# A change to a kernel

A Trainium2 kernel in Tile for eight cores. Each change is traced through the code before it is run; then its result is given, and at the end why.

## The inputs

From the reference program:

~~~python
D_MODEL = 1024
BATCH = 1
SEQ = 512
DEPTH = 1
HEAD_DIM = 64
N_HEADS_SB = 8
N_HEADS_FOX = 8
D_SB = N_HEADS_SB * HEAD_DIM
D_FOX = N_HEADS_FOX * HEAD_DIM
D_FF = 2816
CONV_WIDTH = 3
Q_BLOCK = 128
LN_EPS = 1e-5
DEEPNORM_ALPHA = (2.0 * DEPTH) ** 0.25
DEEPNORM_BETA = (8.0 * DEPTH) ** -0.25
FORGET_BIAS_MEAN = 3.0
SPLIT_SIZES = (D_SB, D_SB, D_SB, D_FOX, D_FOX, D_FOX, N_HEADS_FOX, D_MODEL, D_MODEL)
SPLIT_POINTS = tuple(int(v) for v in np.cumsum(SPLIT_SIZES)[:-1])
N_IN = int(sum(SPLIT_SIZES))
kernel_name = 'hybrid_stickbreak_fox_convglu_deepnorm'
_drawn_inputs = setup_float32
def setup_float32(seed: int = 0) -> dict:
    key = jax.random.key(0)
    ks = jax.random.split(key, 16)
    f32 = jnp.float32
    x = jax.random.normal(ks[0], (BATCH, SEQ, D_MODEL), f32)
    col_scale = np.ones((N_IN,), np.float32)
    bounds = (0,) + SPLIT_POINTS + (N_IN,)
    for idx in (2, 5):
        col_scale[bounds[idx]:bounds[idx + 1]] = DEEPNORM_BETA
    bias_offset = np.zeros((N_IN,), np.float32)
    bias_offset[bounds[6]:bounds[7]] = FORGET_BIAS_MEAN
    w_in = jax.random.normal(ks[1], (DEPTH, D_MODEL, N_IN), f32) * D_MODEL ** -0.5 * jnp.asarray(col_scale)
    b_in = 0.02 * jax.random.normal(ks[2], (DEPTH, N_IN), f32) + jnp.asarray(bias_offset)
    w_proj_sb = jax.random.normal(ks[3], (DEPTH, D_SB, D_MODEL), f32) * D_SB ** -0.5 * DEEPNORM_BETA
    w_proj_fox = jax.random.normal(ks[4], (DEPTH, D_FOX, D_MODEL), f32) * D_FOX ** -0.5 * DEEPNORM_BETA
    w_out = jax.random.normal(ks[5], (DEPTH, D_MODEL, D_MODEL), f32) * D_MODEL ** -0.5 * DEEPNORM_BETA
    ln1_g = 1.0 + 0.02 * jax.random.normal(ks[6], (DEPTH, D_MODEL), f32)
    ln1_b = 0.02 * jax.random.normal(ks[7], (DEPTH, D_MODEL), f32)
    w_up = jax.random.normal(ks[8], (DEPTH, D_MODEL, 2 * D_FF), f32) * D_MODEL ** -0.5
    w_conv = jax.random.normal(ks[9], (DEPTH, CONV_WIDTH, D_FF), f32) * CONV_WIDTH ** -0.5
    b_conv = 0.02 * jax.random.normal(ks[10], (DEPTH, D_FF), f32)
    w_down = jax.random.normal(ks[11], (DEPTH, D_FF, D_MODEL), f32) * D_FF ** -0.5 * DEEPNORM_BETA
    ln2_g = 1.0 + 0.02 * jax.random.normal(ks[12], (DEPTH, D_MODEL), f32)
    ln2_b = 0.02 * jax.random.normal(ks[13], (DEPTH, D_MODEL), f32)
    return {'x': x, 'w_in': w_in, 'b_in': b_in, 'w_proj_sb': w_proj_sb,
            'w_proj_fox': w_proj_fox, 'w_out': w_out, 'ln1_g': ln1_g, 'ln1_b': ln1_b,
            'w_up': w_up, 'w_conv': w_conv, 'b_conv': b_conv, 'w_down': w_down,
            'ln2_g': ln2_g, 'ln2_b': ln2_b}
def setup_float32(seed=0):
    import zlib
    import numpy as np
    out = dict(_drawn_inputs(seed))
    spreads = {}
    factors = {'ln1_b': 2.741, 'b_conv': 8.0, 'ln2_g': 2.892, 'ln2_b': 2.747}
    for name, (base, spread) in spreads.items():
        noise = np.random.default_rng([zlib.crc32(name.encode()), seed]).standard_normal(out[name].shape)
        drawn = base * np.exp(spread * noise) if base else spread * noise
        out[name] = __import__('jax').numpy.asarray(drawn.astype(out[name].dtype))
    for name, factor in factors.items():
        out[name] = (out[name] * factor).astype(out[name].dtype)
    return out
def setup_inputs():
    return {k: jnp.asarray(v).astype(jnp.bfloat16) for k, v in setup_float32(0).items()}
~~~

## The kernel

This version passes the check below.

~~~python
from concourse import mybir
import concourse.bass as bass
from concourse.libnrt import PhysicalAddress, get_dma_mask_from_physical, logical_to_physical_core_id
from contextlib import ExitStack
G8 = [list(range(8))]
ALPHA = 2.0 ** 0.25
EPS = 1e-5
NEG = -1e30
BF = mybir.dt.bfloat16
F32 = mybir.dt.float32
ACTF = mybir.ActivationFunctionType
ALU = mybir.AluOpType
ENG = mybir.EngineType
FW = [128, 128, 96]
CORES = ("core_a", "core_b", "hbm")
def input_shard_spec():
    return {"w_conv": (None, None, CORES), "b_conv": (None, CORES)}
def kernel(tc, ins, outs):
    nc = tc.nc
    x, out = ins["x"][0], outs[0][0]
    w_in, b_in = ins["w_in"][0], ins["b_in"]
    with (
        tc.sbuf_pool(name="sb", bufs=1) as sb,
        tc.psum_pool(name="ps", bufs=1) as pp,
        tc.manual_schedule(engines={ENG.PE, ENG.DVE, ENG.Activation, ENG.SP}),
        ExitStack() as ctx,
    ):
        def ps(bank, shape=(128, 512), dt=F32):
            return pp.tile(list(shape), dt, tag=f"b{bank}", name=f"ps{bank}")
        def wcols(p, base, n, mul):
            return w_in[:, bass.ds(p * mul + base, n)].rearrange("(t p) c -> p t c", p=128)
        xs = sb.tile([128, 4, 1024], BF, name="xs", tag="xs")
        pa = nc.scalar.partition_id()
        for c in range(3):
            nc.sync.dma_start(out=xs[:, c, :], in_=x[c * 128:(c + 1) * 128, :])
        pid = nc.sync.partition_id()
        rr = sb.tile([4, 128], BF, name="rr")
        brv = sb.tile([128, 130], BF, name="brv")
        nc.vector.memset(brv[:], 0.0)
        wf = sb.tile([128, 8, 1], BF, name="wf")
        wqk = sb.tile([128, 8, 2, 2, 64], BF, name="wqk")
        wv = sb.tile([128, 8, 128], BF, name="wv")
        wg = sb.tile([128, 8, 2, 128], BF, name="wg")
        def load_qk(eng, p, h):
            for qk in range(2):
                eng.dma_start(out=wqk[:, :, h, qk, :], in_=wcols(p, (h * 3 + qk) * 512, 64, 64))
        def load_bqk(h):
            nc.sync.dma_start(
                out=rr[h:h + 1, :].rearrange("o (i c) -> o i c", i=2),
                in_=b_in[0:1, 1536 * h:1536 * h + 1024].rearrange("o (i c) -> o i c", i=2)[:, :, bass.ds(pid * 64, 64)],
            )
        load_qk(nc.scalar, pa, 0)
        nc.sync.dma_start(out=xs[:, 3, :], in_=x[384:512, :])
        load_bqk(0)
        nc.sync.dma_start(out=wf[:], in_=wcols(pid, 3072, 1, 1))
        nc.sync.dma_start(out=brv[0:1, 128:129], in_=b_in[0:1, bass.ds(pid + 3072, 1)])
        load_bqk(1)
        nc.sync.dma_start(
            out=rr[2:4, :], in_=b_in[0:1, 3080:5128].rearrange("o (g c) -> (o g) c", g=2)[:, bass.ds(pid * 128, 128)]
        )
        load_qk(nc.sync, pid, 1)
        nc.sync.dma_start(
            out=brv[0:1, 0:128].rearrange("o (h c) -> o h c", h=2),
            in_=b_in[0:1, 1024:4096].rearrange("o (h c) -> o h c", h=2)[:, :, bass.ds(pid * 64, 64)],
        )
        for h in range(2):
            nc.sync.dma_start(out=wv[:, :, h * 64:(h + 1) * 64], in_=wcols(pid, (h * 3 + 2) * 512, 64, 64))
        for g in (1, 0):
            nc.sync.dma_start(out=wg[:, :, g, :], in_=wcols(pid, 3080 + g * 1024, 128, 128))
        wp = [sb.tile([128, 4, 1024], BF, name=f"wp{h}", tag=f"wp{h}") for h in range(2)]
        for h, nm in ((0, "w_proj_sb"), (1, "w_proj_fox")):
            nc.sync.dma_start(out=wp[h][:], in_=ins[nm][0].rearrange("(p t) n -> p t n", t=4))
        xr = sb.tile([128, 512], BF, name="xr")
        for h in range(2):
            nc.sync.dma_start(out=xr[64 * h:64 * h + 64, :], in_=x[bass.ds(pid * 64, 64), 512 * h:512 * h + 512])
        lnp = sb.tile([128, 2, 512], BF, name="lnp")
        lnw = sb.tile([8, 512], BF, name="lnw")
        lnr = sb.tile([16, 128], BF, name="lnr")
        cw = sb.tile([4, 352], BF, name="cw")
        def gate_on(d, dep):
            tc.add_manual_dep(
                d.ins, dep.ins.name, mybir.DependencyInfo(mybir.DependencyClass.Sync, mybir.DependencyReason.DATA),
                reason="bulk load behind an exchange",
            )
        wout = sb.tile([128, 8, 1024], BF, name="wout")
        wup = sb.tile([128, 8, 2, 352], BF, name="wup")
        wd = sb.tile([128, 8, 3, 1024], BF, name="wd")
        wdv = ins["w_down"][0].rearrange("(r f) n -> f r n", r=8)
        def load_wout(dep, hs):
            for h in hs:
                d = nc.sync.dma_start(
                    out=wout[:, 2 * h:2 * h + 2, :],
                    in_=ins["w_out"][0, 256 * h:256 * h + 256, :].rearrange("(t p) n -> p t n", p=128),
                )
                if dep is not None:
                    gate_on(d, dep)
        def load_wd(dep, j, hs):
            for h in hs:
                d = nc.sync.dma_start(
                    out=wd[0:FW[j], 2 * h:2 * h + 2, j, :], in_=wdv[j * 128:j * 128 + FW[j], 2 * h:2 * h + 2, :]
                )
                if dep is not None:
                    gate_on(d, dep)
        load_wout(None, range(2))
        def const(name, dt, base_val, sel=None, eng=nc.gpsimd):
            t = sb.tile([128, 128], dt, name=name)
            eng.memset(t[:], base_val)
            if sel is not None:
                op, fill, step, mult = sel
                nc.gpsimd.affine_select(
                    out=t[:], in_=t[:], compare_op=op, fill=fill, base=0, pattern=[[step, 128]], channel_multiplier=mult
                )
            return t
        wz = sb.tile([128, 512], BF, name="wz")
        nc.vector.memset(wz[:], 0.0)
        ident = const("ident", BF, 0.0, (ALU.not_equal, 1.0, -1, 1), nc.vector)
        tri_neg = const("tri_neg", BF, -1.0, (ALU.is_ge, 0.0, -1, 1), nc.vector)
        neg1 = const("neg1", BF, -1.0, None, nc.vector)
        m_sb = const("m_sb", BF, 0.0, (ALU.is_gt, NEG, 1, -1), nc.vector)
        m_fq = const("m_fq", BF, 0.0, (ALU.is_ge, NEG, -1, 1), nc.vector)
        s32 = const("s32", BF, 1.0 / 32)
        ones = sb.tile([128, 512], BF, name="ones")
        nc.gpsimd.memset(ones[:], 1.0)
        zf = sb.tile([128, 512], F32, name="zf")
        nc.gpsimd.memset(zf[:], 0.0)
        pairm = const("pairm", F32, 0.0, (ALU.not_equal, 1.0 / 1024, -1, 1))
        for b in (64, -64):
            nc.gpsimd.affine_select(
                out=pairm[:], in_=pairm[:], compare_op=ALU.not_equal, fill=1.0 / 1024, base=b, pattern=[[-1, 128]],
                channel_multiplier=1,
            )
        sel = sb.tile([8, 4, 2, 64], BF, name="sel")
        nc.gpsimd.memset(sel[:], 0.0)
        nc.gpsimd.affine_select(
            out=sel[:], in_=sel[:], compare_op=ALU.not_equal, fill=1.0, base=0, pattern=[[-2, 4], [-1, 2], [0, 64]],
            channel_multiplier=1,
        )
        nc.gpsimd.dma_start(out=cw[0:3, :], in_=ins["w_conv"][0])
        nc.gpsimd.dma_start(out=cw[3:4, :], in_=ins["b_conv"][:, :])
        for i, nm in enumerate(("ln1_g", "ln1_b")):
            nc.gpsimd.dma_start(out=lnr[8 * i:8 * i + 8, :], in_=ins[nm].rearrange("a (m p) -> (a m) p", p=128))
        for i, nm in enumerate(("ln1_g", "ln1_b", "ln2_g", "ln2_b")):
            nc.gpsimd.dma_start(out=lnw[2 * i:2 * i + 2, :], in_=ins[nm].rearrange("a (h n) -> (a h) n", h=2))
        fat = sb.tile([128, 2, 8, 256], BF, name="fat")
        fa = [fat[:, h] for h in range(2)]
        nc.gpsimd.memset(fat[:], 0.0)
        eps = sb.tile([128, 1], F32, name="eps")
        nc.vector.memset(eps[:], EPS)
        dum = sb.tile([128, 8], F32, name="dum")
        def preload(func, col):
            nc.scalar.activation(dum[:, col:col + 1], eps[:], func)
        preload(ACTF.Softplus, 0)
        def warm(bank, n):
            w = ps(bank)
            for _ in range(n):
                nc.tensor.matmul(w[:], wz[:, 0:128], wz[:], start=True, stop=True)
        warm(7, 5)
        xT = sb.tile([128, 4, 8, 128], BF, name="xT")
        qkp = [[ps(5), ps(6)], None]
        qT = sb.tile([128, 512], BF, name="qT")
        kT = sb.tile([128, 512], BF, name="kT")
        def trans(c):
            for a in range(2):
                tp = ps(2 * (c % 2) + a, (128, 4, 128), BF)
                for k in range(4):
                    nc.tensor.transpose(tp[:, k, :], xs[:, c, (4 * a + k) * 128:(4 * a + k + 1) * 128], ident[:])
                (nc.scalar.copy if a == 0 else nc.vector.tensor_copy)(xT[:, c, 4 * a:4 * a + 4, :], tp[:])
        fq = ps(4)
        fhl = [sb.tile([128, 512], BF, name=f"fhl{i}") for i in range(2)]
        def forget_parts():
            for k in range(8):
                g = k % 4
                nc.tensor.matmul(
                    fq[32 * g:32 * g + 32, :], wf[:, k, :].to_broadcast([128, 32]), xT[:, :, k, :], start=(k < 4), stop=(k >= 4),
                    skip_group_check=True,
                )
        def forget_split():
            nc.scalar.copy(fhl[0][:], fq[:])
            nc.vector.tensor_tensor(fhl[1][:], fq[:], fhl[0][:], ALU.subtract)
        def qk_mm(h, ks, c=None):
            cs = slice(0, 512) if c is None else slice(128 * c, 128 * c + 128)
            for k in ks:
                for i in range(2):
                    nc.tensor.matmul(
                        qkp[h][i][64 * i:64 * i + 64, cs], wqk[:, k, h, i, :], xT[:, :, k, :] if c is None else xT[:, c, k, :],
                        start=(k == 0), stop=(k == 7),
                    )
        def qk_out(h):
            nc.vector.tensor_scalar(
                qT[64 * h:64 * h + 64, :], qkp[h][0][0:64, :], bc[0:64, h:h + 1], 0.125, ALU.add, ALU.mult
            )
            nc.scalar.activation(kT[64 * h:64 * h + 64, :], qkp[h][1][64:128, :], ACTF.Identity, bias=bc[64:128, h:h + 1])
        trans(0)
        trans(1)
        trans(2)
        warm(7, 2)
        qk_mm(0, range(8), 0)
        qk_mm(0, range(8), 1)
        trans(3)
        qk_mm(0, range(8), 2)
        bcp = ps(7, (128, 4), BF)
        nc.tensor.transpose(bcp[:], rr[:], ident[0:4, 0:4])
        bc = sb.tile([128, 4], F32, name="bc")
        nc.vector.tensor_copy(bc[:], bcp[:])
        qk_mm(0, range(8), 3)
        qk_out(0)
        qkp[1] = [ps(7), ps(3)]
        forget_parts()
        forget_split()
        zsb = [ps(0), ps(1), ps(2, (128, 256))]
        spt = [sb.tile([128, w], BF, name=f"sp{i}") for i, w in enumerate((512, 512, 256))]
        pst = [sb.tile([128, w], BF, name=f"psb{i}") for i, w in enumerate((512, 512, 256))]
        LOC = [(0, 0), (1, 0), (2, 0), (1, 384)]
        FLOC = {3: (0, 0), 2: (1, 0), 1: (2, 0), 0: (1, 384)}
        def blk(ts, j, a=0, b=None):
            t, o = LOC[j]
            return ts[t][:, o + a:o + (512 - 128 * j if b is None else b)]
        def fblk(i, a=0):
            t, o = FLOC[i]
            return zqb[t][:, o + a:o + 128 * (i + 1)]
        for j in range(4):
            nc.tensor.matmul(
                blk(zsb, j), kT[0:64, 128 * j:128 * j + 128], qT[0:64, 128 * j:512], start=(j != 3), stop=False,
                skip_group_check=True,
            )
        for j in (0, 1, 3, 2):
            nc.tensor.matmul(blk(zsb, j, 0, 128), ident[:], m_sb[:], start=False, stop=True, skip_group_check=True)
        qk_mm(1, range(0, 4))
        fp_ = ps(6)
        nc.tensor.matmul(fp_[:], brv[:, 128:129].to_broadcast([128, 128]), ones[:], start=True, stop=False)
        for i in range(2):
            nc.tensor.matmul(fp_[:], s32[:], fhl[i][:], start=False, stop=(i == 1))
        for i in range(3):
            nc.scalar.activation(spt[i][:], zsb[i][:], ACTF.Softplus)
        lsp = sb.tile([128, 512], F32, name="lsp")
        nc.scalar.activation(lsp[:], fp_[:], ACTF.Softplus, scale=-1.0)
        ncum = sb.tile([128, 512], F32, name="ncum")
        nc.vector.tensor_tensor_scan(ncum[:], lsp[:], zf[:], 0.0, ALU.add, ALU.add)
        qk_mm(1, range(4, 8))
        qk_out(1)
        preload(ACTF.Exp, 1)
        vp = [ps(b, (128, 2, 128)) for b in (5, 6)]
        vv = sb.tile([128, 4, 128], BF, name="vv")
        def v_mm(c):
            o = vp[c // 2][:, c % 2, :]
            for k in range(8):
                nc.tensor.matmul(o, xT[:, c, k, :], wv[:, k, :], start=(k == 0), stop=False)
            nc.tensor.matmul(o, ones[:, 0:128], brv[:, 0:128], start=False, stop=True)
        for j in range(4):
            nc.tensor.matmul(blk(zsb, j), tri_neg[:], blk(spt, j), start=False, stop=(j == 3), skip_group_check=True)
            for jj in range(j + 1, 4):
                nc.tensor.matmul(
                    blk(zsb, j, 128 * (jj - j)), neg1[:], blk(spt, jj), start=False, stop=(jj == 3), skip_group_check=True
                )
        zqb = [ps(4), ps(7), ps(3, (128, 256))]
        for i in (3, 2, 1, 0):
            nc.tensor.matmul(
                fblk(i), qT[64:128, 128 * i:128 * i + 128], kT[64:128, 0:128 * (i + 1)], start=(i != 0), stop=False,
                skip_group_check=True,
            )
            if i == 3:
                nc.tensor.matmul(fblk(i, 128 * i), ident[:], m_fq[:], start=False, stop=True, skip_group_check=True)
        for i in (2, 0, 1):
            nc.tensor.matmul(fblk(i, 128 * i), ident[:], m_fq[:], start=False, stop=True, skip_group_check=True)
        zc = sb.tile([128, 4, 512], F32, name="zc")
        nmx = sb.tile([128, 4], F32, name="nmx")
        den = sb.tile([128, 4], F32, name="den")
        rden = sb.tile([128, 4], F32, name="rden")
        pf = sb.tile([128, 4, 512], BF, name="pf")
        def fox_max(i):
            W = 128 * (i + 1)
            nc.vector.tensor_tensor_reduce(
                zc[:, i, 0:W], fblk(i), ncum[:, 0:W], -1.0, 3e38, ALU.add, ALU.min, accum_out=nmx[:, i:i + 1]
            )
            nc.scalar.activation(
                pf[:, i, 0:W], zc[:, i, 0:W], ACTF.Exp, scale=-1.0, bias=nmx[:, i:i + 1], accum_out=den[:, i:i + 1]
            )
        def fox_norm(i):
            W = 128 * (i + 1)
            nc.vector.reciprocal(rden[:, i:i + 1], den[:, i:i + 1])
            nc.vector.tensor_scalar(pf[:, i, 0:W], pf[:, i, 0:W], rden[:, i:i + 1], None, ALU.mult)
        for c in range(4):
            v_mm(c)
        for i in (3, 2, 1, 0):
            fox_max(i)
            if i:
                nc.scalar.activation(pst[3 - i][:], zsb[3 - i][:], ACTF.Exp)
        fox_norm(3)
        fox_norm(2)
        nc.vector.tensor_copy(vv[:, 0:2, :], vp[0][:])
        fox_norm(1)
        fox_norm(0)
        nc.scalar.copy(vv[:, 2:4, :], vp[1][:])
        ptt = sb.tile([128, 4, 512], BF, name="ptt")
        ptb = [ps(4, (128, 7, 128), BF), ps(3, (128, 3, 128), BF)]
        PT0 = {3: (0, 0), 2: (0, 4), 1: (1, 0), 0: (1, 2)}
        def fox_t(i):
            t, o = PT0[i]
            for j in range(i + 1):
                nc.tensor.transpose(ptb[t][:, o + j, :], pf[:, i, 128 * j:128 * j + 128], ident[:])
        def fox_tc(i, cp):
            t, o = PT0[i]
            return cp(ptt[:, 0:i + 1, 128 * i:128 * i + 128], ptb[t][:, o:o + i + 1, :])
        ob = [ps(5)]
        oT = sb.tile([128, 512], BF, name="oT")
        gs = [sb.tile([128, 512], BF, name=f"gs{g}") for g in range(2)]
        def gate_mm(g, z, ks):
            for k in ks:
                nc.tensor.matmul(z[:], wg[:, k, g, :], xT[:, :, k, :], start=(k == 0), stop=(k == 7))
        gz = [ps(7), ps(0)]
        gate_mm(1, gz[0], range(0, 4))
        fox_t(3)
        fox_t(2)
        gate_mm(1, gz[0], range(4, 6))
        fox_t(1)
        fox_t(0)
        gate_mm(1, gz[0], range(6, 8))
        fox_tc(3, nc.vector.tensor_copy)
        fox_tc(2, nc.scalar.copy)
        fox_tc(1, nc.vector.tensor_copy)
        fox_tc(0, nc.vector.tensor_copy)
        for j in (0, 1, 3, 2):
            nc.tensor.matmul(
                ob[0][0:64, 128 * j:512], vv[:, j, 0:64], blk(pst, j), start=(j == 0), stop=(j == 2), skip_group_check=True
            )
        gev1 = nc.vector.tensor_scalar(gs[1][:], gz[0][:], bc[:, 3:4], None, ALU.add)
        osb = nc.scalar.copy(oT[0:64, :], ob[0][0:64, :])
        for a in (1, 0):
            b = ps((3, 6)[a], (128, 256))
            for i in (2 * a + 1, 2 * a):
                for j in range(i + 1):
                    nc.tensor.matmul(
                        b[64:128, 128 * (i % 2):128 * (i % 2) + 128], vv[:, j, 64:128], ptt[:, j, 128 * i:128 * i + 128],
                        start=(j == 0), stop=(j == i), skip_group_check=True,
                    )
            cp_ = nc.vector.tensor_copy if a else nc.scalar.copy
            ofx = cp_(oT[64:128, 256 * a:256 * a + 256], b[64:128, :])
        gate_mm(0, gz[1], range(0, 8))
        gev = nc.scalar.activation(gs[0][:], gz[1][:], ACTF.Identity, bias=bc[:, 2:3])
        oa = [sb.tile([128, 4, 64], BF, name=f"oa{h}") for h in range(2)]
        ga = [sb.tile([128, 8, 64], BF, name=f"ga{g}") for g in range(2)]
        xgt = sb.tile([128, 4, 8, 2, 64], BF, name="xgt", tag="xs")
        ag = [sb.tile([128, 8, 64], BF, name=f"ag{j}") for j in range(3)]
        col = tc.collective(
            replica_groups=G8,
            shared_outs=[oa[0][:], oa[1][:], ga[0][:], ga[1][:], xgt[:]] + [a[0:w] for a, w in zip(ag, FW)], sems=11,
        )
        cc = ctx.enter_context(col)
        def send(dst, src, sem, **pat):
            inc = cc.remote_dma_broadcast_einops(dst, src, remote_sem=cc.sems[sem], **pat)
            cc.wait_inc(cc.sems[sem], inc, acquire=[dst])
        def send_g(g):
            send(ga[g][:], gs[g][:], 2 + g, rearrange="R p (S f) -> S p R f", sizes=dict(S=8))
        send_g(1)
        for h in (0, 1):
            send(oa[h][:], oT[64 * h:64 * h + 64, :], h, rearrange="R (p t) (S f) -> S (R p) t f", sizes=dict(t=4, S=8))
        send_g(0)
        load_wout(osb, range(2, 4))
        for g in range(2):
            d = nc.sync.dma_start(
                out=wup[:, :, g, :],
                in_=ins["w_up"][0][:, bass.ds(pid * 352 + g * 2816, 352)].rearrange("(t p) c -> p t c", p=128),
            )
            gate_on(d, gev)
        load_wd(None, 0, range(3))
        gt = sb.tile([128, 2, 512], F32, name="gt")
        for g in (1, 0):
            nc.scalar.activation(gt[:, g, :], ga[g][:].rearrange("p r f -> p (r f)"), ACTF.Tanh, scale=0.5)
        ar = sb.tile([128, 512], F32, name="ar")
        nc.vector.tensor_scalar(ar[:], xr[:], ALPHA, None, ALU.mult)
        cp = ps(5, (128, 32), BF)
        for j in range(3):
            nc.tensor.transpose(cp[0:FW[j], 4 * j:4 * j + 4], cw[:, 128 * j:128 * j + FW[j]], ident[0:4, 0:4])
        nc.tensor.transpose(cp[:, 12:28], lnr[:], ident[0:16, 0:16])
        pc = sb.tile([128, 28], F32, name="pc")
        for j in range(3):
            nc.vector.tensor_copy(pc[0:FW[j], 4 * j:4 * j + 4], cp[0:FW[j], 4 * j:4 * j + 4])
        nc.vector.tensor_copy(pc[:, 12:28], cp[:, 12:28])
        preload(ACTF.Sqrt, 2)
        mgh = sb.tile([128, 512], BF, name="mgh")
        mgs = sb.tile([128, 512], BF, name="mgs")
        mg = [sb.tile([128, 4, 64], BF, name=f"mg{a}") for a in range(2)]
        yp = {(1, 0): ps(3, (128, 4, 64)), (1, 1): ps(4, (128, 4, 64)), (0, 0): ps(1, (128, 4, 64)), (0, 1): ps(2, (128, 4, 64))}
        for a in range(2):
            for h in (0, 1):
                for m in range(4):
                    c0 = (4 * a + m) * 128
                    for t in range(4):
                        nc.tensor.matmul(yp[h, a][:, m, :], wp[h][:, t, c0:c0 + 128], oa[h][:, t, :], start=(t == 0), stop=(t == 3))
                hs = slice(256 * a, 256 * a + 256)
                nc.vector.scalar_tensor_tensor(
                    (mgh if h else mgs)[:, hs], gt[:, h, hs], 1.0, yp[h, a][:].rearrange("p m s -> p (m s)"), ALU.add, ALU.mult
                )
                if h == 1:
                    nc.vector.tensor_tensor(mg[a][:].rearrange("p m s -> p (m s)"), mgs[:, hs], mgh[:, hs], ALU.add)
        lb = [ps(5), ps(6)]
        def ln_row(i, b):
            nc.tensor.matmul(b[:], sel[:, i].rearrange("r h s -> r (h s)"), lnw[:], start=True, stop=True)
        for i in range(2):
            ln_row(i, lb[i])
        mp = ps(7)
        for k in range(8):
            for h in range(2):
                nc.tensor.matmul(
                    mp[64 * h:64 * h + 64, :], mg[k // 4][:, k % 4, :], wout[:, k, 512 * h:512 * h + 512],
                    start=(k == 0), stop=(k == 7), skip_group_check=True,
                )
        def ln_stats(acc, ascale, res, rscale, name, fill):
            z = sb.tile([128, 512], F32, name=f"z{name}", tag="lnz")
            sq = sb.tile([128, 512], F32, name=f"sq{name}", tag="lnsq")
            st = sb.tile([128, 2, 2], F32, name=f"st{name}")
            for h in range(2):
                s_ = slice(256 * h, 256 * h + 256)
                if rscale is None:
                    i0, sc, i1 = acc[:, s_], ascale, res[:, s_]
                else:
                    i0, sc, i1 = res[:, s_], rscale, acc[:, s_]
                nc.vector.scalar_tensor_tensor(z[:, s_], i0, sc, i1, ALU.mult, ALU.add, accum_out=st[:, h, 0:1])
                nc.scalar.activation(sq[:, s_], z[:, s_], ACTF.Square, accum_out=st[:, h, 1:2])
            warm(4, fill[0])
            sp_ = ps(3, (128, 2))
            for h in range(2):
                nc.tensor.matmul(sp_[:], pairm[:], st[:, h, :], start=(h == 0), stop=(h == 1))
            warm(4, fill[1])
            ms = sb.tile([128, 6], F32, name=f"ms{name}")
            nc.vector.tensor_copy(ms[:, 0:1], sp_[:, 0:1])
            nc.vector.scalar_tensor_tensor(ms[:, 2:3], ms[:, 0:1], ms[:, 0:1], sp_[:, 1:2], ALU.mult, ALU.subtract)
            nc.scalar.activation(ms[:, 3:4], ms[:, 2:3], ACTF.Sqrt, scale=-1.0, bias=eps[:])
            return z, ms
        xt1 = [sb.tile([128, 2, 64], BF, name=f"xt1{h}") for h in range(4)]
        z1, ms1 = ln_stats(mp, 0.5, ar, None, "1", (4, 6))
        u1 = sb.tile([128, 512], BF, name="u1")
        zc1 = sb.tile([128, 256], BF, name="zc1")
        nc.vector.tensor_scalar(zc1[:], z1[:, 0:256], ms1[:, 0:1], None, ALU.subtract)
        nc.vector.reciprocal(ms1[:, 4:5], ms1[:, 3:4])
        nc.vector.tensor_scalar(u1[:, 0:256], zc1[:], ms1[:, 4:5], None, ALU.mult)
        nc.vector.tensor_scalar(u1[:, 256:512], z1[:, 256:512], ms1[:, 0:1], ms1[:, 4:5], ALU.subtract, ALU.mult)
        for kk in range(4):
            tp = ps((0, 1, 2, 7)[kk], (128, 2, 64), BF)
            nc.tensor.transpose(tp[:].rearrange("p h s -> p (h s)"), u1[:, 128 * kk:128 * kk + 128], ident[:])
            for h in range(2):
                k = 4 * h + kk
                gc, bc = pc[:, 12 + k:13 + k], pc[:, 20 + k:21 + k]
                if kk % 2:
                    x1e = nc.scalar.activation(xt1[kk][:, h, :], tp[:, h, :], ACTF.Identity, scale=gc, bias=bc)
                else:
                    nc.vector.tensor_scalar(xt1[kk][:, h, :], tp[:, h, :], gc, bc, ALU.mult, ALU.add)
            send(
                xgt[:, kk].rearrange("p r h s -> p r (h s)"), xt1[kk][:].rearrange("p h s -> p (h s)"), 4 + kk,
                repeat="R p f -> S p R f",
            )
        preload(ACTF.Gelu, 3)
        lb += [ps(3), ps(4)]
        for i in (2, 3):
            ln_row(i, lb[i])
        warm(0, 4)
        x1 = sb.tile([128, 512], F32, name="x1")
        nc.vector.tensor_tensor(x1[:], u1[:], lb[0][:], ALU.mult)
        nc.vector.tensor_tensor(x1[:], x1[:], lb[1][:], ALU.add)
        for i in range(2):
            nc.scalar.copy(lnp[:, i, :], lb[2 + i][:])
        up = {}
        UB = {(0, 0): 0, (0, 1): 1, (0, 2): 2, (1, 0): 4, (1, 1): 5, (1, 2): 3}
        def up_mm(g, j, kks=range(4)):
            if (g, j) not in up:
                up[g, j] = ps(UB[g, j])
            mm = None
            for kk in kks:
                for h in range(2):
                    mm = nc.tensor.matmul(
                        up[g, j][0:FW[j], :], wup[:, 4 * h + kk, g, j * 128:j * 128 + FW[j]],
                        xgt[:, kk, :, h, :], start=(kk == 0 and h == 0), stop=(kk == 3 and h == 1),
                    )
            return mm
        cg = [sb.tile([128, 512], F32, name=f"cg{j}") for j in range(3)]
        hg = [sb.tile([128, 512], BF, name=f"hg{j}") for j in range(3)]
        aT = [sb.tile([128, 512], BF, name=f"aT{j}") for j in range(3)]
        def conv(j):
            w = FW[j]
            u, t = up[0, j], cg[j]
            tap = lambda i: pc[0:w, 4 * j + i:4 * j + i + 1]
            nc.scalar.activation(t[0:w, :], u[0:w, :], ACTF.Identity, scale=tap(2), bias=tap(3))
            nc.vector.scalar_tensor_tensor(t[0:w, 1:512], u[0:w, 0:511], tap(1), t[0:w, 1:512], ALU.mult, ALU.add)
            nc.vector.scalar_tensor_tensor(t[0:w, 2:512], u[0:w, 0:510], tap(0), t[0:w, 2:512], ALU.mult, ALU.add)
        for kk in range(3):
            for j in range(3):
                mm = up_mm(0, j, (kk,))
                if (kk, j) == (0, 2):
                    load_wd(mm, 0, range(3, 4))
                elif (kk, j) == (1, 2):
                    load_wd(mm, 1, range(0, 1))
                elif (kk, j) == (2, 2):
                    load_wd(mm, 1, range(1, 2))
        up_mm(0, 0, (3,))
        conv(0)
        up_mm(0, 1, (3,))
        conv(1)
        nc.scalar.activation(hg[0][:], cg[0][:], ACTF.Gelu)
        mm = up_mm(0, 2, (3,))
        load_wd(mm, 1, range(2, 3))
        def val(j):
            w = FW[j]
            mul = nc.vector.tensor_tensor(aT[j][0:w, :], up[1, j][0:w, :], hg[j][0:w, :], ALU.mult)
            send(ag[j][0:w], aT[j][0:w, :], 8 + j, rearrange="R p (S f) -> S p R f", sizes=dict(S=8))
            return mul
        mm = up_mm(1, 0, range(0, 2))
        load_wd(mm, 1, range(3, 4))
        up_mm(1, 0, range(2, 4))
        mul = val(0)
        load_wd(mul, 2, range(0, 1))
        conv(2)
        nc.scalar.activation(hg[1][:], cg[1][:], ACTF.Gelu)
        nc.scalar.activation(hg[2][0:96, :], cg[2][0:96, :], ACTF.Gelu)
        preload(ACTF.Sqrt, 4)
        mm = up_mm(1, 1)
        load_wd(mm, 2, range(1, 2))
        val(1)
        mm = up_mm(1, 2)
        load_wd(mm, 2, range(2, 3))
        mul = val(2)
        load_wd(mul, 2, range(3, 4))
        ctx.close()
        dp = ps(0)
        for j in range(3):
            for r in range(8):
                for h in range(2):
                    nc.tensor.matmul(
                        dp[64 * h:64 * h + 64, :], ag[j][0:FW[j], r, :], wd[0:FW[j], r, j, 512 * h:512 * h + 512],
                        start=(j == 0 and r == 0), stop=(j == 2 and r == 7), skip_group_check=True,
                    )
        ov = out.rearrange("(r s) (h n) -> h s r n", r=8, h=2)
        z2, ms2 = ln_stats(dp, None, x1, ALPHA, "2", (0, 0))
        y2 = sb.tile([128, 512], BF, name="y2")
        for c in range(2):
            s_ = slice(256 * c, 256 * c + 256)
            nc.vector.scalar_tensor_tensor(z2[:, s_], z2[:, s_], ms2[:, 0:1], lnp[:, 0, s_], ALU.subtract, ALU.mult)
            if c == 0:
                nc.vector.reciprocal(ms2[:, 4:5], ms2[:, 3:4])
            nc.vector.scalar_tensor_tensor(y2[:, s_], z2[:, s_], ms2[:, 4:5], lnp[:, 1, s_], ALU.mult, ALU.add)
        def phys(core):
            return logical_to_physical_core_id(core, 0)
        with tc.collective(replica_groups=G8, shared_outs=fa, sems=2) as cc:
            for arm in tc.SwitchCoreId(engines=[ENG.Pool], n=128):
                r = arm.logical % 8
                chip = arm.logical - r
                dst = PhysicalAddress.from_phys(phys(chip))
                masks = [get_dma_mask_from_physical(phys(chip + k), phys(chip)) for k in range(8)]
                for c in range(2):
                    cc.remote_dma(
                        fa[c][:, r, :], y2[:, 256 * c:256 * c + 256], remote_sem=cc.sems[c], pid=dst.pnc,
                        routing_id=dst.rid, dma_engine_mask=masks[r],
                    )
                if r == 0:
                    for c in range(2):
                        cc.wait_inc(cc.sems[c], sum(m.bit_count() for m in masks), acquire=[fa[c]])
        for c in range(2):
            for h, eng in enumerate((nc.sync, nc.scalar)):
                for r0, r1 in ((0, 4), (4, 8)) if c == 0 and h == 0 else ((0, 8),):
                    eng.dma_start(
                        out=ov[h][:, r0:r1, 256 * c:256 * c + 256], in_=fa[c][64 * h:64 * h + 64, r0:r1]
                    )
~~~

## The check

Each version is built for the chip and then run in the instruction-level simulator with its race detector on. The run must end, and the outputs must be finite and agree with the reference within bounds. A version can fail by a data race, a semaphore race, a deadlock, NaN or inf, wrong values, a read of memory that it has not written, or a refusal by the build. The simulator fills memory that was never written with NaN and refuses most reads of bytes that still belong to an earlier tile. Tile gives a tile its slot at its first write; tiles of one tag take their slots in the order in which the code first writes them, while other ready work may be reordered; a deadlock over slots is found when the kernel is built. The race detector takes semaphore waits and drains, with what follows from them, as order. Queue order serves between TensorE's matmuls and transposes, except in the row-tile case below; on another engine it does not order a compute instruction's write after an earlier compute instruction's read, whatever the distance. It also counts as data races, when nothing orders them, two engines on one PSUM bank and 32-partition quadrant, reads included; two matmuls from different row tiles of one tiling mode into one bank and quadrant; and two Pool instructions in which different Q7 cores both read or both write the same 16 partitions, the cores being counted from each operand's start partition. A wait on an engine's compute instruction covers its earlier compute instructions. Most reads of SBUF or PSUM bytes last written under another tensor's name are refused, padding included.

## Change 1, to the kernel above

~~~diff
--- before.py
+++ after.py
@@ -35,8 +35,8 @@
             nc.sync.dma_start(out=xs[:, c, :], in_=x[c * 128:(c + 1) * 128, :])
         pid = nc.sync.partition_id()
         rr = sb.tile([4, 128], BF, name="rr")
-        brv = sb.tile([128, 130], BF, name="brv")
-        nc.vector.memset(brv[:], 0.0)
+        bf = sb.tile([128, 1], BF, name="bf")
+        bvb = sb.tile([128, 128], BF, name="bvb")
         wf = sb.tile([128, 8, 1], BF, name="wf")
         wqk = sb.tile([128, 8, 2, 2, 64], BF, name="wqk")
         wv = sb.tile([128, 8, 128], BF, name="wv")
@@ -53,16 +53,17 @@
         nc.sync.dma_start(out=xs[:, 3, :], in_=x[384:512, :])
         load_bqk(0)
         nc.sync.dma_start(out=wf[:], in_=wcols(pid, 3072, 1, 1))
-        nc.sync.dma_start(out=brv[0:1, 128:129], in_=b_in[0:1, bass.ds(pid + 3072, 1)])
+        nc.sync.dma_start(out=bf[:], in_=b_in[0:1, bass.ds(pid + 3072, 1)].to_broadcast([128, 1]))
         load_bqk(1)
         nc.sync.dma_start(
             out=rr[2:4, :], in_=b_in[0:1, 3080:5128].rearrange("o (g c) -> (o g) c", g=2)[:, bass.ds(pid * 128, 128)]
         )
         load_qk(nc.sync, pid, 1)
-        nc.sync.dma_start(
-            out=brv[0:1, 0:128].rearrange("o (h c) -> o h c", h=2),
-            in_=b_in[0:1, 1024:4096].rearrange("o (h c) -> o h c", h=2)[:, :, bass.ds(pid * 64, 64)],
-        )
+        for h in range(2):
+            nc.sync.dma_start(
+                out=bvb[:, 64 * h:64 * h + 64],
+                in_=b_in[0:1, bass.ds(pid * 64 + 1024 + 1536 * h, 64)].to_broadcast([128, 64]),
+            )
         for h in range(2):
             nc.sync.dma_start(out=wv[:, :, h * 64:(h + 1) * 64], in_=wcols(pid, (h * 3 + 2) * 512, 64, 64))
         for g in (1, 0):
@@ -202,11 +203,13 @@
         nc.tensor.transpose(bcp[:], rr[:], ident[0:4, 0:4])
         bc = sb.tile([128, 4], F32, name="bc")
         nc.vector.tensor_copy(bc[:], bcp[:])
+        nbf = sb.tile([128, 1], F32, name="nbf")
+        nc.vector.tensor_scalar(nbf[:], bf[:], -1.0, None, ALU.mult)
+        hb = sb.tile([128, 2], F32, name="hb")
+        nc.vector.tensor_scalar(hb[:], bc[:, 2:4], 0.5, None, ALU.mult)
         qk_mm(0, range(8), 3)
         qk_out(0)
-        qkp[1] = [ps(7), ps(3)]
-        forget_parts()
-        forget_split()
+        qkp[1] = [ps(5), ps(6)]
         zsb = [ps(0), ps(1), ps(2, (128, 256))]
         spt = [sb.tile([128, w], BF, name=f"sp{i}") for i, w in enumerate((512, 512, 256))]
         pst = [sb.tile([128, w], BF, name=f"psb{i}") for i, w in enumerate((512, 512, 256))]
@@ -218,25 +221,25 @@
         def fblk(i, a=0):
             t, o = FLOC[i]
             return zqb[t][:, o + a:o + 128 * (i + 1)]
-        for j in range(4):
+        for j in (0, 1, 2, 3):
+            nc.tensor.matmul(blk(zsb, j, 0, 128), ident[:], m_sb[:], start=(j != 3), stop=False, skip_group_check=True)
+        forget_parts()
+        forget_split()
+        for j in (0, 1, 3, 2):
             nc.tensor.matmul(
-                blk(zsb, j), kT[0:64, 128 * j:128 * j + 128], qT[0:64, 128 * j:512], start=(j != 3), stop=False,
-                skip_group_check=True,
-            )
-        for j in (0, 1, 3, 2):
-            nc.tensor.matmul(blk(zsb, j, 0, 128), ident[:], m_sb[:], start=False, stop=True, skip_group_check=True)
-        qk_mm(1, range(0, 4))
-        fp_ = ps(6)
-        nc.tensor.matmul(fp_[:], brv[:, 128:129].to_broadcast([128, 128]), ones[:], start=True, stop=False)
+                blk(zsb, j), kT[0:64, 128 * j:128 * j + 128], qT[0:64, 128 * j:512], start=False, stop=True, skip_group_check=True
+            )
+        qk_mm(1, range(0, 2))
+        fp_ = ps(3)
         for i in range(2):
-            nc.tensor.matmul(fp_[:], s32[:], fhl[i][:], start=False, stop=(i == 1))
+            nc.tensor.matmul(fp_[:], s32[:], fhl[i][:], start=(i == 0), stop=(i == 1))
         for i in range(3):
             nc.scalar.activation(spt[i][:], zsb[i][:], ACTF.Softplus)
         lsp = sb.tile([128, 512], F32, name="lsp")
-        nc.scalar.activation(lsp[:], fp_[:], ACTF.Softplus, scale=-1.0)
+        nc.scalar.activation(lsp[:], fp_[:], ACTF.Softplus, scale=-1.0, bias=nbf[:])
         ncum = sb.tile([128, 512], F32, name="ncum")
         nc.vector.tensor_tensor_scan(ncum[:], lsp[:], zf[:], 0.0, ALU.add, ALU.add)
-        qk_mm(1, range(4, 8))
+        qk_mm(1, range(2, 8))
         qk_out(1)
         preload(ACTF.Exp, 1)
         vp = [ps(b, (128, 2, 128)) for b in (5, 6)]
@@ -244,8 +247,7 @@
         def v_mm(c):
             o = vp[c // 2][:, c % 2, :]
             for k in range(8):
-                nc.tensor.matmul(o, xT[:, c, k, :], wv[:, k, :], start=(k == 0), stop=False)
-            nc.tensor.matmul(o, ones[:, 0:128], brv[:, 0:128], start=False, stop=True)
+                nc.tensor.matmul(o, xT[:, c, k, :], wv[:, k, :], start=(k == 0), stop=(k == 7))
         for j in range(4):
             nc.tensor.matmul(blk(zsb, j), tri_neg[:], blk(spt, j), start=False, stop=(j == 3), skip_group_check=True)
             for jj in range(j + 1, 4):
@@ -254,14 +256,12 @@
                 )
         zqb = [ps(4), ps(7), ps(3, (128, 256))]
         for i in (3, 2, 1, 0):
+            nc.tensor.matmul(fblk(i, 128 * i), ident[:], m_fq[:], start=(i != 0), stop=False, skip_group_check=True)
+        for i in (3, 2, 0, 1):
             nc.tensor.matmul(
-                fblk(i), qT[64:128, 128 * i:128 * i + 128], kT[64:128, 0:128 * (i + 1)], start=(i != 0), stop=False,
+                fblk(i), qT[64:128, 128 * i:128 * i + 128], kT[64:128, 0:128 * (i + 1)], start=False, stop=True,
                 skip_group_check=True,
             )
-            if i == 3:
-                nc.tensor.matmul(fblk(i, 128 * i), ident[:], m_fq[:], start=False, stop=True, skip_group_check=True)
-        for i in (2, 0, 1):
-            nc.tensor.matmul(fblk(i, 128 * i), ident[:], m_fq[:], start=False, stop=True, skip_group_check=True)
         zc = sb.tile([128, 4, 512], F32, name="zc")
         nmx = sb.tile([128, 4], F32, name="nmx")
         den = sb.tile([128, 4], F32, name="den")
@@ -283,14 +283,16 @@
             v_mm(c)
         for i in (3, 2, 1, 0):
             fox_max(i)
-            if i:
-                nc.scalar.activation(pst[3 - i][:], zsb[3 - i][:], ACTF.Exp)
-        fox_norm(3)
-        fox_norm(2)
-        nc.vector.tensor_copy(vv[:, 0:2, :], vp[0][:])
-        fox_norm(1)
-        fox_norm(0)
-        nc.scalar.copy(vv[:, 2:4, :], vp[1][:])
+        for i in range(3):
+            nc.scalar.activation(pst[i][:], zsb[i][:], ACTF.Exp)
+        for i in (3, 2, 1, 0):
+            fox_norm(i)
+        def v_out(h):
+            nc.vector.tensor_tensor(
+                vv[:, 2 * h:2 * h + 2, :], vp[h][:], bvb[:].rearrange("p (o c) -> p o c", o=1).to_broadcast([128, 2, 128]), ALU.add
+            )
+        for h in range(2):
+            v_out(h)
         ptt = sb.tile([128, 4, 512], BF, name="ptt")
         ptb = [ps(4, (128, 7, 128), BF), ps(3, (128, 3, 128), BF)]
         PT0 = {3: (0, 0), 2: (0, 4), 1: (1, 0), 0: (1, 2)}
@@ -323,7 +325,7 @@
             nc.tensor.matmul(
                 ob[0][0:64, 128 * j:512], vv[:, j, 0:64], blk(pst, j), start=(j == 0), stop=(j == 2), skip_group_check=True
             )
-        gev1 = nc.vector.tensor_scalar(gs[1][:], gz[0][:], bc[:, 3:4], None, ALU.add)
+        nc.scalar.activation(gs[1][:], gz[0][:], ACTF.Tanh, scale=0.5, bias=hb[:, 1:2])
         osb = nc.scalar.copy(oT[0:64, :], ob[0][0:64, :])
         for a in (1, 0):
             b = ps((3, 6)[a], (128, 256))
@@ -336,7 +338,8 @@
             cp_ = nc.vector.tensor_copy if a else nc.scalar.copy
             ofx = cp_(oT[64:128, 256 * a:256 * a + 256], b[64:128, :])
         gate_mm(0, gz[1], range(0, 8))
-        gev = nc.scalar.activation(gs[0][:], gz[1][:], ACTF.Identity, bias=bc[:, 2:3])
+        gev = nc.scalar.activation(gs[0][:], gz[1][:], ACTF.Tanh, scale=0.5, bias=hb[:, 0:1])
+        preload(ACTF.Gelu, 3)
         oa = [sb.tile([128, 4, 64], BF, name=f"oa{h}") for h in range(2)]
         ga = [sb.tile([128, 8, 64], BF, name=f"ga{g}") for g in range(2)]
         xgt = sb.tile([128, 4, 8, 2, 64], BF, name="xgt", tag="xs")
@@ -352,20 +355,18 @@
         def send_g(g):
             send(ga[g][:], gs[g][:], 2 + g, rearrange="R p (S f) -> S p R f", sizes=dict(S=8))
         send_g(1)
-        for h in (0, 1):
+        for h in (1, 0):
             send(oa[h][:], oT[64 * h:64 * h + 64, :], h, rearrange="R (p t) (S f) -> S (R p) t f", sizes=dict(t=4, S=8))
         send_g(0)
-        load_wout(osb, range(2, 4))
+        load_wout(osb, range(2, 3))
+        load_wout(gev, range(3, 4))
         for g in range(2):
             d = nc.sync.dma_start(
                 out=wup[:, :, g, :],
                 in_=ins["w_up"][0][:, bass.ds(pid * 352 + g * 2816, 352)].rearrange("(t p) c -> p t c", p=128),
             )
             gate_on(d, gev)
-        load_wd(None, 0, range(3))
-        gt = sb.tile([128, 2, 512], F32, name="gt")
-        for g in (1, 0):
-            nc.scalar.activation(gt[:, g, :], ga[g][:].rearrange("p r f -> p (r f)"), ACTF.Tanh, scale=0.5)
+        load_wd(None, 0, range(2))
         ar = sb.tile([128, 512], F32, name="ar")
         nc.vector.tensor_scalar(ar[:], xr[:], ALPHA, None, ALU.mult)
         cp = ps(5, (128, 32), BF)
@@ -376,23 +377,25 @@
         for j in range(3):
             nc.vector.tensor_copy(pc[0:FW[j], 4 * j:4 * j + 4], cp[0:FW[j], 4 * j:4 * j + 4])
         nc.vector.tensor_copy(pc[:, 12:28], cp[:, 12:28])
-        preload(ACTF.Sqrt, 2)
         mgh = sb.tile([128, 512], BF, name="mgh")
         mgs = sb.tile([128, 512], BF, name="mgs")
         mg = [sb.tile([128, 4, 64], BF, name=f"mg{a}") for a in range(2)]
         yp = {(1, 0): ps(3, (128, 4, 64)), (1, 1): ps(4, (128, 4, 64)), (0, 0): ps(1, (128, 4, 64)), (0, 1): ps(2, (128, 4, 64))}
-        for a in range(2):
-            for h in (0, 1):
+        def merge(h, a):
+            hs = slice(256 * a, 256 * a + 256)
+            nc.vector.scalar_tensor_tensor(
+                (mgh if h else mgs)[:, hs], ga[h][:].rearrange("p r f -> p (r f)")[:, hs], 1.0,
+                yp[h, a][:].rearrange("p m s -> p (m s)"), ALU.add, ALU.mult,
+            )
+            if h == 0:
+                nc.vector.tensor_tensor(mg[a][:].rearrange("p m s -> p (m s)"), mgs[:, hs], mgh[:, hs], ALU.add)
+        for h in (1, 0):
+            for a in range(2):
                 for m in range(4):
                     c0 = (4 * a + m) * 128
                     for t in range(4):
                         nc.tensor.matmul(yp[h, a][:, m, :], wp[h][:, t, c0:c0 + 128], oa[h][:, t, :], start=(t == 0), stop=(t == 3))
-                hs = slice(256 * a, 256 * a + 256)
-                nc.vector.scalar_tensor_tensor(
-                    (mgh if h else mgs)[:, hs], gt[:, h, hs], 1.0, yp[h, a][:].rearrange("p m s -> p (m s)"), ALU.add, ALU.mult
-                )
-                if h == 1:
-                    nc.vector.tensor_tensor(mg[a][:].rearrange("p m s -> p (m s)"), mgs[:, hs], mgh[:, hs], ALU.add)
+                merge(h, a)
         lb = [ps(5), ps(6)]
         def ln_row(i, b):
             nc.tensor.matmul(b[:], sel[:, i].rearrange("r h s -> r (h s)"), lnw[:], start=True, stop=True)
@@ -424,15 +427,15 @@
             warm(4, fill[1])
             ms = sb.tile([128, 6], F32, name=f"ms{name}")
             nc.vector.tensor_copy(ms[:, 0:1], sp_[:, 0:1])
-            nc.vector.scalar_tensor_tensor(ms[:, 2:3], ms[:, 0:1], ms[:, 0:1], sp_[:, 1:2], ALU.mult, ALU.subtract)
-            nc.scalar.activation(ms[:, 3:4], ms[:, 2:3], ACTF.Sqrt, scale=-1.0, bias=eps[:])
+            nc.vector.tensor_scalar(ms[:, 1:2], sp_[:, 0:1], -1.0, None, ALU.mult)
+            nc.vector.scalar_tensor_tensor(ms[:, 2:3], ms[:, 0:1], ms[:, 1:2], sp_[:, 1:2], ALU.mult, ALU.add)
+            nc.gpsimd.tensor_scalar(ms[:, 4:5], ms[:, 2:3], EPS, -0.5, ALU.add, ALU.pow)
             return z, ms
         xt1 = [sb.tile([128, 2, 64], BF, name=f"xt1{h}") for h in range(4)]
         z1, ms1 = ln_stats(mp, 0.5, ar, None, "1", (4, 6))
         u1 = sb.tile([128, 512], BF, name="u1")
         zc1 = sb.tile([128, 256], BF, name="zc1")
         nc.vector.tensor_scalar(zc1[:], z1[:, 0:256], ms1[:, 0:1], None, ALU.subtract)
-        nc.vector.reciprocal(ms1[:, 4:5], ms1[:, 3:4])
         nc.vector.tensor_scalar(u1[:, 0:256], zc1[:], ms1[:, 4:5], None, ALU.mult)
         nc.vector.tensor_scalar(u1[:, 256:512], z1[:, 256:512], ms1[:, 0:1], ms1[:, 4:5], ALU.subtract, ALU.mult)
         for kk in range(4):
@@ -449,7 +452,6 @@
                 xgt[:, kk].rearrange("p r h s -> p r (h s)"), xt1[kk][:].rearrange("p h s -> p (h s)"), 4 + kk,
                 repeat="R p f -> S p R f",
             )
-        preload(ACTF.Gelu, 3)
         lb += [ps(3), ps(4)]
         for i in (2, 3):
             ln_row(i, lb[i])
@@ -459,6 +461,7 @@
         nc.vector.tensor_tensor(x1[:], x1[:], lb[1][:], ALU.add)
         for i in range(2):
             nc.scalar.copy(lnp[:, i, :], lb[2 + i][:])
+        load_wd(x1e, 0, range(2, 3))
         up = {}
         UB = {(0, 0): 0, (0, 1): 1, (0, 2): 2, (1, 0): 4, (1, 1): 5, (1, 2): 3}
         def up_mm(g, j, kks=range(4)):
@@ -511,7 +514,6 @@
         conv(2)
         nc.scalar.activation(hg[1][:], cg[1][:], ACTF.Gelu)
         nc.scalar.activation(hg[2][0:96, :], cg[2][0:96, :], ACTF.Gelu)
-        preload(ACTF.Sqrt, 4)
         mm = up_mm(1, 1)
         load_wd(mm, 2, range(1, 2))
         val(1)
@@ -534,8 +536,6 @@
         for c in range(2):
             s_ = slice(256 * c, 256 * c + 256)
             nc.vector.scalar_tensor_tensor(z2[:, s_], z2[:, s_], ms2[:, 0:1], lnp[:, 0, s_], ALU.subtract, ALU.mult)
-            if c == 0:
-                nc.vector.reciprocal(ms2[:, 4:5], ms2[:, 3:4])
             nc.vector.scalar_tensor_tensor(y2[:, s_], z2[:, s_], ms2[:, 4:5], lnp[:, 1, s_], ALU.mult, ALU.add)
         def phys(core):
             return logical_to_physical_core_id(core, 0)
~~~

### Trace

1. The hunks, in order.
 - `brv` and its memset go; `bf` [128,1] and `bvb` [128,128] come, filled by SP broadcast DMAs.
 - `nbf` and `hb` are new DVE products. `qkp[1]` moves from banks 7, 3 to 5, 6.
 - Stick-breaking masks come first, then `forget_parts`, then the scores. `qk_mm(1)` splits at 2; `fp_` moves to bank 3; the forget bias enters through `bias=nbf[:]`.
 - `v_mm` loses its bias matmul. Fox masks precede the fox scores. The `pst` Exps follow all `fox_max`; `v_out` adds `bvb`.
 - `gs` becomes a Tanh on ACT, `gt` goes, and the Gelu preload moves up.
 - Sends of `oa` run h = 1, 0. `wout` and `wd` loads are regated.
 - `merge` runs h = 1 first and reads `ga`.
 - LayerNorm replaces Sqrt and reciprocal by a Pool `pow`.

2. The bias loads. For `bvb`, `bass.ds(pid * 64 + 1024 + 1536 * h, 64)` starts at 1024 for pid 0, h 0 and ends at 448+2560+64 = 3072 for pid 7, h 1. The sections of 512 put v at 1024 and fox v at 2560, so the columns match and stay inside 5128. The two DMAs fill disjoint halves of all 128 partitions. `bf` takes one element at 3072+pid into every partition. Zero steps are on the source only, which the Trainium skill's DMA page permits. No read of `brv` remains after the removal of the `fp_` and `v_mm` bias matmuls. Every byte of both tiles is written before DVE reads it.

3. Does starting the stick-breaking banks with a 128-column mask lose anything? Masks go j = 0, 1, 2, 3 with `start=(j != 3)`. j=0 clears bank 0 and sets columns 0:128; j=1 does so in bank 1; j=2 in bank 2 (columns 0:128 of 256); j=3 writes bank 1 columns 384:512 without start, where the bits were cleared by j=1, hence overwrites. The scores then use `start=False`: bank 0 columns 0:128 add and 128:512 overwrite, since their bits are clear. Bank 1 gets 0:384 from j=1 (128 add, 256 overwrite) and 384:512 from j=3 (add). Bank 2 adds 128 and overwrites 128. The PSUM page of the Trainium skill states exactly this add-or-overwrite rule. All columns are written before Softplus reads, and the later `tri_neg` and `neg1` products find set bits. The values are the old sums in another order; -1e30 plus a score is still -1e30.

4. Fox masks: i=3 starts bank 4 at 384:512; i=2 starts bank 7 at 256:384; i=1 starts bank 3 at 128:256; i=0 writes bank 7 at 384:512 without start, after i=2's clear. The scores run 3, 2, 0, 1: `fblk(2)` covers 0:384 of bank 7 and `fblk(0)` 384:512. Nothing remains unwritten. Within each bank the partial-row scores come from one row position only (0 for stick-breaking, 64 for fox); the masks are full K=128 products. No two row tiles of one mode meet in a bank.

5. Bank turnover.
 - Bank 5, 6: `qkp[0]`, then `qkp[1]`, then `vp`. The first write of `qkp[1]` waits for `qk_out(0)`, whose inputs are earlier PE work; `vp` waits for `qk_out(1)`, which follows `qk_mm(1, range(2, 8))`.
 - Bank 3: `trans(3)`, `fp_`, `zqb[2]`, `ptb[1]`. `zqb[2]` waits for the `lsp` activation, which needs only earlier work.
 - Bank 7: `bcp`, `zqb[1]`, `gz[0]`. Bank 4: `fq`, `zqb[0]`, `ptb[0]`; the `forget_split` reads come before.
 First writes follow code order in each tag. On ACT, `forget_split` follows `qk_out(0)`, then Softplus, `lsp`, `qk_out(1)`; on DVE the scan precedes `qk_out(1)`. Each wait points backwards, so no cycle forms.

6. Forget bias: the old result was softplus(-(f+b)); now scale -1 and bias `nbf` = -b give softplus(-f-b). `nbf` is F32 [128,1] in SBUF, a legal ACT bias. `fp_` now opens with `start=(i == 0)`, so no stale sum enters.

7. Value bias: `v_out` has PSUM `vp[h]` and SBUF `bvb` broadcast over the middle dimension, one PSUM input. Its columns repeat for each chunk, as the bias should. The two chunk groups in one bank are sequential, so the second start clears bits of a finished group and leaves its data. `vv` is written completely before PE reads it.

8. Gates: the old path sent z+b, then took tanh of half. The new one sends tanh(0.5z+0.5b) with `hb` = half of `bc[:, 2:4]`; column 1 serves g=1 and column 0 g=0, matching `bc[:, 3:4]` and `bc[:, 2:3]`. `merge` reads `ga[h]`, plus 1, times `yp`. `hb` is built before the later rebinding of the Python name `bc`. `gev1` has no other reader.

9. `merge` order: h=1 writes both halves of `mgh`; h=0 writes `mgs` halves and then adds into `mg[a]`. Both inputs exist, and `wout` products come later. Sends keep semaphore index h, so swapping their order changes no pairing. The `ga` read moves from ACT to DVE, behind `acquire=[dst]` of the send.

10. Loads: `wout` pieces 0, 1 early, then 2 and 3. `wd` j=0: 0, 1 ungated, 2 on `x1e`, 3 on the first up matmul. `x1e` is bound at kk=3, before its use. All four pieces are present; the gates name earlier ACT or PE instructions.

11. LayerNorm. `ms[:, 1:2]` is -mean; `ms[:, 2:3]` = mean·(-mean)+E[z²], the variance, with one PSUM tensor input. Pool then gives (var+EPS)^-0.5 into `ms[:, 4:5]`, from SBUF to SBUF, so the no-PSUM rule holds. Column 4 is what `u1` and `y2` read; columns 3 and 5 have no reader. Partition start is 0 on every operand, so Q7 shares agree with other Pool work.
 Can Pool be stuck behind a receive wait when `pow` is needed? Sends before the first LayerNorm deliver `oa` and `ga`, which it needs anyway; the `xt1` sends depend on it and cannot precede it. The second `pow` comes after `ctx.close()`, and the final remote DMAs depend on it through `y2`. No cycle. The Trainium skill does not say whether Pool accepts `pow`; that stays the residual uncertainty. The base is positive, so no NaN arises.

12. The riskiest new access is the score accumulation with `start=False` over partly cleared banks; `start=(j != 3)` and `start=(i != 0)` close it. Space shrinks, as `gt` (4 KiB per partition) goes. A second risk is the Pool `pow`, where nothing printed speaks against it. The forecast is a pass.

Verdict before the run: it passes the check (chance of passing: 86 in 100).

### Result

The version was refused by the build.

~~~text
AssertionError: tensor_scalar on nc.gpsimd: op0=add and op1=pow must each be one of bypass, add, subtract, mult, max, min, is_equal, is_gt, is_ge, is_le, is_lt, the Pool engine's TENSOR_SCALAR op set (neuron-cc: NCC_IXCG966 "Instruction engine check failed (Pool)"; a bit-vector op pair is a Vector-engine-only form there, NCC_IBIR766). not_equal and the bit-vector ops run on nc.vector.tensor_scalar; divide, pow, mod and abs_max on neither engine's tensor_scalar
~~~

## Trying a fix

The message refuses a `tensor_scalar` on `nc.gpsimd` with `op0=add` and `op1=pow`. The change's only such line is `nc.gpsimd.tensor_scalar(ms[:, 4:5], ms[:, 2:3], EPS, -0.5, ALU.add, ALU.pow)` in `ln_stats`. `add` is in the printed Pool set, `pow` is not. The message adds that `pow` runs on neither engine's `tensor_scalar`, so a move to `nc.vector` fails too. A repair must supply (variance + EPS)^-0.5 in `ms[:, 4:5]` for `u1` and `y2`, without `pow` in a `tensor_scalar`. The change turned `ms[:, 2:3]` into the positive variance, so a ScalarE `Sqrt` with `bias=eps[:]` and default scale, then a VectorE `reciprocal`, gives it. Both callers share `ln_stats`, so one place covers both LayerNorms; no other line uses `ALU.pow`.

~~~diff
--- before.py
+++ after.py
@@ -430,5 +430,6 @@
             nc.vector.tensor_scalar(ms[:, 1:2], sp_[:, 0:1], -1.0, None, ALU.mult)
             nc.vector.scalar_tensor_tensor(ms[:, 2:3], ms[:, 0:1], ms[:, 1:2], sp_[:, 1:2], ALU.mult, ALU.add)
-            nc.gpsimd.tensor_scalar(ms[:, 4:5], ms[:, 2:3], EPS, -0.5, ALU.add, ALU.pow)
+            nc.scalar.activation(ms[:, 3:4], ms[:, 2:3], ACTF.Sqrt, bias=eps[:])
+            nc.vector.reciprocal(ms[:, 4:5], ms[:, 3:4])
             return z, ms
         xt1 = [sb.tile([128, 2, 64], BF, name=f"xt1{h}") for h in range(4)]
~~~

Both new instructions have forms that the passing kernel already used, and no `pow` remains. The scale must be +1, because the subtraction was reversed; the old -1 would give NaN. Column 3 is written before `reciprocal` reads it, and column 4 before `u1` and `y2` do. No tile or bank is added. The refusal came while the kernel was being built, so a race or an error in a later line may still be hidden; the bank moves look sound. Chance of passing: 87 in 100.

The patched version passed the check.

The run confirms that the `pow` line was the fault and that no second one stood behind it in the check; the patched version was not run on a chip. The patch cures the fault for the check. It gives up the change's aim of keeping LayerNorm off `Sqrt`: ScalarE and VectorE again produce the inverse root, now with no `Sqrt` preload. The reciprocal could equally stand at the two callers, before `u1` and `y2`.

## Why change 1 failed

The rule that decides the case comes from the message: the builder checks both ops of a `tensor_scalar` on `nc.gpsimd` against the Pool engine's op set, while the instruction is being built. One accepted op does not carry the other. The message names the engine and the two ops, and no shape, value or schedule. Before the change LayerNorm was protected because it used no power op: the inverse root was `ACTF.Sqrt` on ACT followed by `nc.vector.reciprocal`.

On a chip. The build refuses this version, so no program exists and nothing reaches a chip.

The trace in hindsight. Step 11 went wrong. It named the right operation, checked memory space, partition start, waits and the sign of the base, and left open whether Pool accepts `pow`. Step 12 turned that gap into "nothing printed speaks against it" and forecast a pass. Legality of the op was assumed, not established.

The printed code offered a warning, not proof: the kernel before the change never uses `ALU.pow`, and it reaches the inverse root by two other instructions. The ScalarE page of the Trainium skill likewise builds an inverse root from VectorE's reciprocal and a Sqrt activation.

Step 5 leaves out `warm(7, ...)` in bank 7, harmlessly. Step 10 says that `wd` piece 3 of j=0 is gated on the first up matmul. In fact `load_wd(mm, 0, range(3, 4))` runs at `(kk, j) == (0, 2)`, so its gate is the last matmul of the third `up_mm` call, which is harmless too. Steps 3, 6 and 8 hold, and the patched version keeps the masks, forget bias and gates that they describe.

To carry over. When a change brings in a new ALU op or moves one to another engine, check the op set of the engine that runs it for that very instruction, both op0 and op1; for tensor_scalar, `pow` is accepted on neither Pool nor DVE according to the message.
